# A change to a kernel

A Trainium2 kernel in Tile. Each change is traced through the code before it is run; then its result is given, and at the end why.

## The inputs

From the reference program:

~~~python
D_MODEL = 1024
BATCH = 1
SEQ = 2048
DEPTH = 1
N_MIXERS = 4
EXPAND = 2
EXP_WIDTH = EXPAND * D_MODEL
CHUNK = 128
GM_HEADS = 8
GM_HEAD_DIM = EXP_WIDTH // GM_HEADS
CONV_WIDTH = 31
SHORT_CONV_WIDTH = 3
POOL_WINDOWS = (2, 4, 8, 16)
POOL_GROUP = EXP_WIDTH // len(POOL_WINDOWS)
EPS = 1e-6
N_GM = (DEPTH + 3) // N_MIXERS
N_CV = (DEPTH + 2) // N_MIXERS
N_SC = (DEPTH + 1) // N_MIXERS
N_PL = DEPTH // N_MIXERS
kernel_name = "hybrid_interleaved_conv_pool_gmlp_encoder"
_first_inputs = setup_inputs
_narrow_inputs = setup_inputs
~~~

The reference program's inputs, by name, type and shape:

~~~text
x: float32 [1, 2048, 1024]
c: float32 [1, 1024]
norm_g: float32 [1, 1024]
ada_w: float32 [1, 1024, 3072]
ada_b: float32 [1, 3072]
gm_w_in: float32 [1, 1024, 6144]
gm_ln_g: float32 [1, 2048]
gm_ln_b: float32 [1, 2048]
gm_sp_w: float32 [1, 8, 128, 128]
gm_sp_b: float32 [1, 8, 128]
gm_w_out: float32 [1, 2048, 1024]
cv_w_in: float32 [0, 1024, 6144]
cv_dw_w: float32 [0, 31, 2048]
cv_dw_b: float32 [0, 2048]
cv_ln_g: float32 [0, 2048]
cv_ln_b: float32 [0, 2048]
cv_w_out: float32 [0, 2048, 1024]
sc_w_in: float32 [0, 1024, 8192]
sc_conv_w: float32 [0, 3, 2048]
sc_w_out: float32 [0, 2048, 1024]
pl_w_in: float32 [0, 1024, 4096]
pl_w: float32 [0, 4, 512, 512]
pl_b: float32 [0, 4, 512]
pl_scale: float32 [0, 2048]
pl_w_out: float32 [0, 2048, 1024]
final_g: float32 [1024]
~~~

## The kernel

This version passes the check below. Parts that the changes do not touch are left out, as marked.

~~~python
from contextlib import ExitStack
from functools import partial
import concourse.bass as bass
import concourse.tile as tile
from concourse import mybir
from concourse.masks import make_identity
from concourse._compat import with_exitstack
F32 = mybir.dt.float32
F32R = mybir.dt.float32r
BF16 = mybir.dt.bfloat16
AF = mybir.ActivationFunctionType
ALU = mybir.AluOpType
PSUM = bass.MemoryType.PSUM
DRAM = bass.MemoryType.DRAM
P = 128
EPS = 1e-6
@with_exitstack
def kernel_body(
    ctx: ExitStack,
    tc: tile.TileContext,
    x: bass.AP,
    c: bass.AP,
# ... lines 23 to 33 left out
):
    nc = tc.nc
    T, D = x.shape
    E = w_out.shape[0]
    H = sp_w.shape[0]
    NB = 2
    TB = T // NB
    HT = TB // 2
    NCH = TB // P
    KD = D // P
    KH = KD // 2
    KE = E // P
    FU = E // H
    FB = 512
    NDB = D // FB
    NF = 2
    NP = 5
    const = ctx.enter_context(tc.tile_pool(name="const", bufs=1))
    spool = ctx.enter_context(tc.tile_pool(name="spool", bufs=1))
    wraw = ctx.enter_context(tc.tile_pool(name="wraw", bufs=1))
    whp = ctx.enter_context(tc.tile_pool(name="whp", bufs=4))
    wlp = ctx.enter_context(tc.tile_pool(name="wlp", bufs=4))
    stat = ctx.enter_context(tc.tile_pool(name="stat", bufs=1, side="right"))
    small = ctx.enter_context(tc.tile_pool(name="small", bufs=2, side="right"))
    cp = ctx.enter_context(tc.tile_pool(name="cp", bufs=15, side="right"))
    acc = ctx.enter_context(tc.tile_pool(name="acc", bufs=6, space=PSUM))
    aux = ctx.enter_context(tc.tile_pool(name="aux", bufs=2, space=PSUM))
    dram = ctx.enter_context(tc.tile_pool(name="dram", bufs=1, space=DRAM))
    def acc_bank(name):
        return acc.tile([P, 512], F32, tag="acc", name=name)
    def aux_bank(name):
        return aux.tile([P, 512], F32, tag="aux", name=name)
    A11, A12, A22, S1, S2, S3, S4 = range(7)
    v_dram = [dram.tile([P, NCH, FB], F32, name=f"v_dram{j}") for j in range(H // 2)]
    g_dram = [
        [dram.tile([P, 2, NB, HT], F32, name=f"g_dram{i}_{j}") for j in range(H // 2)]
        for i in range(7)
    ]
    h_dram = dram.tile([P, KD, TB], F32, name="h_dram")
    hs_dram = {
        i: [dram.tile([P, HT], F32, name=f"hs_dram{i}_{k}") for k in range(KH)]
        for i in range(3, 7)
    }
    c1_dram = [dram.tile([P, HT], F32, name=f"c1_dram{i}") for i in range(4 + NP)]
    c11_dram = [dram.tile([P, HT], F32, name=f"c11_dram{j}") for j in range(NP)]
    gate_dram = dram.tile([1, D], F32, name="gate_dram")
    addt_dram = dram.tile([P, KE, P], F32, name="addt_dram")
    mhalf = const.tile([P, NCH], F32, name="mhalf")
    mscale = const.tile([P, KD], F32, name="mscale")
    mshift = const.tile([P, KD], F32, name="mshift")
    c_act = const.tile([P, KD], F32, name="c_act")
    lm = const.tile([P, NCH], F32, name="lm")
    lr = const.tile([P, NCH], F32, name="lr")
    mv = const.tile([P, NCH, 2], F32, name="mv")
    lncols = const.tile([P, 2 * KE], F32, name="lncols")
    R_LG, R_LB = 0, KE
    nc.vector.memset(mhalf, -0.5)
    ident = const.tile([P, P], F32, name="ident")
    make_identity(nc, ident)
    ones = const.tile([P, P], F32, name="ones")
    nc.vector.memset(ones, 1.0)
    rows = const.tile([P, P], F32, name="rows")
    spT = const.tile([P, H, P], F32, name="spT")
    n_stat = NCH * (H // 2) * 6
    stats = stat.tile([P, n_stat + 16], F32, name="stats")[:, :n_stat].rearrange(
        "p (n i s) -> p n i s", n=NCH, s=6
    )
    ones_r = stat.tile([P, P], F32R, name="ones_r")
    nc.scalar.activation(ones_r, ones, AF.Copy)
    cols = stat.tile([P, 4 * KD], F32, name="cols")
    ssq = stat.tile([P, 44, 2], F32, name="ssq")
# ... lines 105 to 110 left out
    def rstd_of(ss, n, name):
        r = small.tile([P, n], F32, tag="rstd", name=name)
        m = small.tile([P, n], F32, tag="rstd_in", name=name + "_m")
        nc.vector.tensor_scalar(m, ss, 1.0 / D, EPS, op0=ALU.mult, op1=ALU.add)
        nc.gpsimd.tensor_tensor(r, m, mhalf[:, :n], op=ALU.pow)
        return r
    def normalize_steps(xt, name):
        sq = c_tile(f"sq_{name}", (P, D), BF16)
        ss = small.tile([P, 1], F32, tag="ss", name=f"ss_{name}")
        nc.scalar.activation(sq, xt, AF.Square, accum_out=ss)
        r = rstd_of(ss, 1, f"r_{name}")
        yield
        nc.vector.tensor_scalar(xt, xt, r, None, op0=ALU.mult)
        yield
    def normalize_x(xt, name):
        for _ in normalize_steps(xt, name):
            pass
    def split(hi, lo, src):
        nc.scalar.activation(hi, src, AF.Copy)
        nc.vector.tensor_tensor(lo, src, hi.bitcast(F32), op=ALU.subtract)
    def split_w(src, name, shape=(P, KH, P)):
        hi = whp.tile(list(shape), F32R, tag="hi", name=f"hi_{name}")
        lo = wlp.tile(list(shape), F32R, tag="lo", name=f"lo_{name}")
        split(hi, lo, src)
        return hi, lo
    def mm3(ps, sh, sl, mh, ml, first, last):
        nc.tensor.matmul(ps, lhsT=sh, rhs=mh, start=first, stop=False)
        nc.tensor.matmul(ps, lhsT=sh, rhs=ml, start=False, stop=False)
        nc.tensor.matmul(ps, lhsT=sl, rhs=mh, start=False, stop=last)
    def c_tile(name, shape=(P, HT), dt=F32):
        return cp.tile(list(shape), dt, tag="c", name=name)
    S = [[None] * KH for _ in range(7)]
    def s_slot(i, k, part, dt, name, shape=(P, HT)):
        return spool.tile(list(shape), dt, tag=f"s{part}{i}_{k}", name=name)
    def put(b, i, k, src):
        hi = s_slot(i, k, "h", F32R, f"sh_{b}_{i}_{k}")
        lo = s_slot(i, k, "l", F32R, f"sl_{b}_{i}_{k}")
        split(hi, lo, src)
        S[i][k] = (hi, lo)
    def strassen_sums(a11, a12, a21, a22, t3, t1, t2, t4, store):
        for i, t, p, q, o in (
            (S3, t3, a11, a21, ALU.subtract), (S1, t1, a21, a22, ALU.add),
            (S2, t2, t1, a11, ALU.subtract), (S4, t4, a12, t2, ALU.subtract),
        ):
            nc.vector.tensor_tensor(t, p, q, op=o)
            store(i, t)
    R_C, R_G, R_SH, R_SC, NR = 0, KD, 2 * KD, 3 * KD, 4 * KD
    def mod_load(pool, j):
        if j % 3 == 2:
            aw = pool.tile([P, 2, KD, P], F32, tag="aw", name=f"aw_{j}")
        else:
            aw = wraw.tile([P, 2, KD, P], F32, tag=f"raw{j % 3}", name=f"aw_{j}")
        for s in range(2):
            nc.sync.dma_start(aw[:, s], ada_v[:, :, s * D + j * P:s * D + (j + 1) * P])
        return aw
    def mod_sum(j, aw):
        am = s_slot(A22, j % KH, "hl"[j // KH], F32, f"am_{j}", (P, 2, 2, P))
        for k in range(KD):
            a, ck = am[:, k % 2], c_act[:, k:k + 1]
            if k < 2 and j:
                nc.scalar.activation(a, aw[:, :, k, :], AF.Copy, scale=ck)
            elif k < 2:
                nc.vector.tensor_scalar(a, aw[:, :, k, :], ck, None, op0=ALU.mult)
            else:
                nc.vector.scalar_tensor_tensor(a, aw[:, :, k, :], ck, a, op0=ALU.mult, op1=ALU.add)
            if k in (3, 5, 6):
                yield None
        nc.vector.tensor_tensor(am[:, 0], am[:, 0], am[:, 1], op=ALU.add)
        pm = aux_bank(f"pm_{j}")
        for s in (1, 0):
            nc.tensor.matmul(
                pm[:, s:s + 1], lhsT=am[:, 0, s, :], rhs=ones[:, 0:1], start=True, stop=True
            )
        yield pm
    def mod_cols(cols, j, pm):
        nc.vector.tensor_tensor(
            mscale[:, j:j + 1], pm[:, 1:2], cols[:, R_SC + j:R_SC + j + 1], op=ALU.add
        )
        nc.vector.tensor_scalar(
            mscale[:, j:j + 1], mscale[:, j:j + 1], 1.0, cols[:, R_G + j:R_G + j + 1],
            op0=ALU.add, op1=ALU.mult,
        )
        nc.vector.tensor_tensor(
            mshift[:, j:j + 1], pm[:, 0:1], cols[:, R_SH + j:R_SH + j + 1], op=ALU.add
        )
    def modulate(out, src, k):
        nc.scalar.activation(
            out, src, AF.Identity, bias=mshift[:, k:k + 1], scale=mscale[:, k:k + 1]
        )
    def load_half(pool, m):
        tiles = []
        for ch in range(HT // P):
            xt = pool.tile([P, D], F32, tag="x", name=f"x_{m}_{ch}", bufs=4)
            t0 = m * HT + ch * P
            nc.sync.dma_start(xt, x[t0:t0 + P, :])
            tiles.append(xt)
        return tiles
    def transpose_half(tiles, m, k, bank):
        ps = bank(f"psx_{m}_{k}")
        for ch, xt in enumerate(tiles):
            nc.tensor.transpose(ps[:, ch * P:(ch + 1) * P], xt[:, k * P:(k + 1) * P], ident)
        return ps
    def first_load(k):
        r = slice(k * P, (k + 1) * P)
        i = S1 if k < KH else S2
        wv = s_slot(i, k % KH, "h", F32, f"wfv_{k}")
        nc.sync.dma_start(wv, w_in[r, E:E + FB])
        wu = s_slot(i, k % KH, "l", F32, f"wfu_{k}", (P, NF, P))
        nc.sync.dma_start(
            wu, w_in[r, 0:NF * FU].rearrange("p (j f) -> p j f", f=FU)[:, :, 0:P]
        )
        return wv, wu
    def first_split(k, raws):
        return split_w(raws[0], f"wfv_{k}", (P, FB)), split_w(raws[1], f"wfu_{k}", (P, NF, P))
    class Unit:
        def __init__(self, b, kind, j):
            self.b, self.kind, self.j = b, kind, j
            self.name = f"{b}_{kind}_{j}"
            self.c11 = self.c12 = self.u2 = self.raw = None
            self.saved = b == 0 and kind == "u" and j < NP
            self.func = AF.Silu if kind == "z" else AF.Gelu_apprx_tanh
        def load(self):
            tag = "raw0" if self.kind == "u" else "raw1"
            raw = wraw.tile([P, KD, FU], F32, tag=tag, name=f"raw_{self.name}")
            nc.sync.dma_start(raw, wq[self.kind][:, :, self.j * FU:(self.j + 1) * FU])
            self.raw = raw
            self.b11, self.b12 = raw[:, 0:KH, 0:P], raw[:, 0:KH, P:FU]
            self.b21, self.b22 = raw[:, KH:KD, 0:P], raw[:, KH:KD, P:FU]
        def prod(self, i, w, name):
            hi, lo = w
            ps = acc_bank(f"{name}_{self.name}")
            for k in range(KH):
                mm3(ps, hi[:, k, :], lo[:, k, :], *S[i][k], k == 0, k == KH - 1)
            return ps
        def tile(self, name):
            return c_tile(f"{name}_{self.name}")
        def finish(self, t):
            nc.scalar.activation(t, t, self.func)
        def add(self, ps, t, out=None):
            nc.vector.tensor_tensor(t if out is None else out, ps, t, op=ALU.add)
        def first(self, ps1, ps2):
            if ps2 is None:
                self.c1 = self.tile("c1")
                nc.scalar.activation(self.c1, ps1, AF.Copy)
                nc.sync.dma_start(c1_dram[4 + self.j], self.c1)
            else:
                t = self.tile("c11")
                self.add(ps2, self.c1, t)
                self.finish(t)
                nc.sync.dma_start(c11_dram[self.j], t)
        def ahead_load(self):
            c0 = self.j * FU
            self.ahead = []
            for r in range(2):
                t = c_tile(f"wa_{r}_{self.name}", (P, KH, P))
                nc.sync.dma_start(t, wq["u"][:, r * KH:(r + 1) * KH, c0:c0 + P])
                self.ahead.append(t)
        def weights(self, p, k=0):
            def sub(t, s):
                nc.vector.tensor_tensor(t, s, t, op=ALU.subtract)
            n = f"{p}_{self.name}"
            if self.saved and p in ("p1", "p2"):
                return split_w(self.ahead[p == "p2"], n)
            if p == "p1":
                return split_w(self.b11, n)
            sub(self.b11, self.b12 if p == "p5" else self.b22)
            w = split_w(self.b11, n)
            if p == "p6":
                sub(self.b11, self.b21)
                sub(self.b12, self.b22)
            return w
        def multiply(self, p, k, w):
            if self.saved and p == "p1":
                self.first(self.prod(A11, w, p), None)
            elif self.saved and p == "p2":
                self.first(None, self.prod(A12, w, p))
            elif p == "p1":
                self.p1(w)
            elif p == "p5":
                self.p5(w)
            else:
                self.p6(w)
        def p1(self, w=None):
            self.c1 = self.tile("c1")
            if self.saved:
                nc.sync.dma_start(self.c1, c1_dram[4 + self.j])
            else:
                ps = self.prod(A11, w or self.weights("p1"), "p1")
                nc.scalar.activation(self.c1, ps, AF.Copy)
        def p5(self, w=None):
            self.ps5 = self.prod(S1, w or self.weights("p5"), "p5")
        def p6(self, w=None):
            ps = self.prod(S2, w or self.weights("p6"), "p6")
            self.u2 = self.c1 if self.saved else self.tile("u2")
            self.u4 = self.tile("u4")
            self.add(ps, self.c1, self.u2)
            self.add(self.ps5, self.u2, self.u4)
        def p3(self):
            w = split_w(self.b22, f"b22_{self.name}")
            ps = self.prod(S4, w, "p3")
            self.c12 = self.tile("c12")
            self.add(ps, self.u4, self.c12)
            self.finish(self.c12)
        def p7(self):
            w = split_w(self.b12, f"t3_{self.name}")
            ps = self.prod(S3, w, "p7")
            self.c22 = self.tile("c22") if self.c12 is None else self.u4
            self.add(ps, self.u4, self.c22)
            self.finish(self.c22)
            self.add(ps, self.u2)
        def p4(self):
            w = split_w(self.b11, f"t4_{self.name}")
            ps = self.prod(A22, w, "p4")
            self.add(ps, self.u2)
            self.finish(self.u2)
        def p2(self):
            if self.saved:
                self.c11 = self.tile("c11")
                nc.sync.dma_start(self.c11, c11_dram[self.j])
                return
            w = split_w(self.b21, f"b21_{self.name}")
            ps = self.prod(A12, w, "p2")
            self.c11 = self.c1
            self.add(ps, self.c1)
            self.finish(self.c11)
        def parts(self):
            return {(0, 0): self.c11, (0, 1): self.c12, (1, 0): self.u2, (1, 1): self.c22}
    class Group:
        LEFT = {"p1": A11, "p2": A12, "p5": S1, "p6": S2, "p3": S4, "p7": S3, "p4": A22}
        def __init__(self, b, g):
            self.b, self.g = b, g
            self.name = f"{b}_v_{g}"
            self.q, self.c1, self.u4, self.left = {}, {}, {}, {}
            self.spilled = b == 0 and g == 1
        def load(self, r, f, slot):
            pool = wraw if slot[0] == "r" else vp
            t = pool.tile([P, KH, FB], F32, tag=slot, name=f"b{r}{f}_{self.name}", bufs=1)
            c0 = E + (2 * self.g + f) * FB
            nc.sync.dma_start(t, w_k[:, r * KH:(r + 1) * KH, c0:c0 + FB])
            self.q[r, f] = t
        def weights(self, p, k):
            def sub(t, s):
                nc.vector.tensor_tensor(t, s, t, op=ALU.subtract)
            b11, b12, b21, b22 = [
                self.q[rf][:, k] if rf in self.q else None
                for rf in ((0, 0), (0, 1), (1, 0), (1, 1))
            ]
            if p == "p5":
                sub(b11, b12)
            elif p == "p6":
                sub(b11, b22)
            elif p == "p3":
                sub(b12, b22)
            w = {"p2": b21, "p3": b22, "p7": b12}.get(p, b11)
            hl = split_w(w, f"{p}_{k}_{self.name}", (P, FB))
            if p == "p6":
                sub(b11, b21)
            return hl
# ... lines 369 to 382 left out
        def evict(self, p, ch, ps):
            def tile(name):
                return c_tile(f"{name}_{ch}_{self.name}", (P, FB))
            def add(t, s, o=None):
                nc.vector.tensor_tensor(t if o is None else o, t, s, op=ALU.add)
            if p == "p1":
                self.c1[ch] = tile("c1")
                nc.scalar.activation(self.c1[ch], ps, AF.Copy)
                if self.spilled:
                    nc.sync.dma_start(c1_dram[ch], self.c1[ch])
            elif p == "p2":
                t = tile("c11")
                add(self.c1[ch], ps, t)
                self.finish(0, 0, ch, t)
            elif p == "p5":
                self.u4[ch] = tile("u4")
                nc.scalar.activation(self.u4[ch], ps, AF.Copy)
            elif p == "p6":
                add(self.c1[ch], ps)
                add(self.u4[ch], self.c1[ch])
            elif p == "p3":
                t = tile("c12")
                add(self.u4[ch], ps, t)
                self.finish(0, 1, ch, t)
            elif p == "p7":
                add(self.u4[ch], ps)
                self.finish(1, 1, ch, self.u4[ch])
                add(self.c1[ch], ps)
            else:
                add(self.c1[ch], ps)
                self.finish(1, 0, ch, self.c1[ch])
        def finish(self, m, f, ch, t):
            i, n = 2 * self.g + f, m * (HT // P) + ch
            nc.scalar.activation(t, t, AF.Gelu_apprx_tanh)
            nc.vector.bn_stats(stats[:, n, i, :], t)
            nc.sync.dma_start(v_dram[i][:, n, :], t)
            self.left[n] = self.left.get(n, 2) - 1
            if self.g and not self.left[n]:
                nc.vector.bn_aggr(mv[:, n, :], stats[:, n])
    def project_v(seq, hook, right=()):
        steps = [
            (n, g, p, k)
            for n, (g, p) in enumerate(seq) for k in range(KH if isinstance(g, Group) else 1)
        ]
        right = list(right)
        for i, (n, g, p, k) in enumerate(steps):
            for _, g2, p2, k2 in steps[len(right):i + 4]:
                right.append(g2.weights(p2, k2))
            g.multiply(p, k, right[i])
            if i + 1 == len(steps) or steps[i + 1][0] > n:
                hook(n)
    def load_v(b, j, mv, lr):
        vt = vp.tile([P, NCH, FU], F32, tag=f"v{j % 2}", name=f"vn_{b}_{j}", bufs=1)
        nc.sync.dma_start(vt, v_dram[j // 2][:, :, j % 2 * FU:(j % 2 + 1) * FU])
        for ch in range(NCH):
            nc.scalar.activation(
                vt[:, ch, :], vt[:, ch, :], AF.Identity, bias=lm[:, ch:ch + 1],
                scale=lr[:, ch:ch + 1],
            )
        at = vp.tile([P, 2, P], F32, tag="at", name=f"at_{b}_{j}")
        nc.sync.dma_start(at, addt_dram[:, 2 * j:2 * j + 2, :])
        return vt, at
# ... lines 445 to 448 left out
        pm = (acc_bank if spare else aux_bank)(f"pmix_{n}")
# ... lines 450 to 465 left out
        def store(i, t):
            nc.sync.dma_start(g_dram[i][u.j // 2][:, u.j % 2, u.b], t)
# ... lines 468 to 475 left out
    def prepare_ln():
        lrows = c_tile("lrows", (P, P))
        nc.sync.dma_start(lrows[0:KE, :], ln_g.rearrange("o (k p) -> (o k) p", p=P))
        nc.sync.dma_start(lrows[KE:2 * KE, :], ln_b.rearrange("o (k p) -> (o k) p", p=P))
        yield
        ps = aux_bank("ps_lrows")
        nc.tensor.transpose(ps[:, :2 * KE], lrows[:2 * KE, :], ident[:2 * KE, :2 * KE])
        nc.vector.tensor_copy(lncols, ps[:, :2 * KE])
    def prepare_spatial(g):
# ... lines 485 to 492 left out
        ps = aux_bank(f"ps_sp_{g}")
# ... lines 494 to 499 left out
        ps = aux_bank(f"ps_rs_{g}")
        sum_rows(ps, spT[:, 4 * g:4 * g + 4, :].rearrange("p h q -> p (h q)"), f"rs_{g}")
        at = vp.tile([P, 4, 2, P], F32, tag="hx", name=f"addt_{g}", bufs=1)
# ... lines 503 to 513 left out
    def sum_rows(ps, src, name):
        hi, lo = c_tile(f"sh_{name}", dt=F32R), c_tile(f"sl_{name}", dt=F32R)
        split(hi, lo, src)
        for n, t in enumerate((hi, lo)):
            nc.tensor.matmul(ps, lhsT=ones_r, rhs=t, start=n == 0, stop=n == 1)
    def prepare_gate(n, gate_sum):
        k, db = divmod(n, NDB)
        sl = slice(db * FB, (db + 1) * FB)
        gw = c_tile(f"gw_{n}", (P, FB))
        nc.sync.dma_start(gw, ada_v[:, k, 2 * D + db * FB:2 * D + (db + 1) * FB])
        ck = c_act[:, k:k + 1]
        if k == 0:
            nc.vector.tensor_scalar(gate_sum[:, sl], gw, ck, None, op0=ALU.mult)
        else:
            nc.vector.scalar_tensor_tensor(
                gate_sum[:, sl], gw, ck, gate_sum[:, sl], op0=ALU.mult, op1=ALU.add
            )
    def finish_gate(gate_sum):
        for b in range(NDB):
            ps = aux_bank(f"ps_gate_{b}")
            sl = slice(b * FB, (b + 1) * FB)
            grow = c_tile(f"grow_{b}")
            nc.sync.dma_start(grow[0:1, :], ada_b[:, 2 * D + b * FB:2 * D + (b + 1) * FB])
            sum_rows(ps, gate_sum[:, sl], f"gate_{b}")
            nc.vector.tensor_tensor(grow[0:1, :], ps[0:1, :], grow[0:1, :], op=ALU.add)
            nc.sync.dma_start(gate_dram[:, sl], grow[0:1, :])
    def prepare_h(tp):
        xt = vp.tile([P, D], F32, tag="hx", name=f"x_1_{tp}", bufs=1)
        t0 = TB + tp * P
        nc.sync.dma_start(xt, x[t0:t0 + P, :])
        yield
        normalize_x(xt, f"1_{tp}")
        yield
        for i in range(KD // 4):
            ps = aux_bank(f"psh_{tp}_{i}")
            ht = c_tile(f"ht_{tp}_{i}", (P, 4, P))
            for kk in range(4):
                k = 4 * i + kk
                nc.tensor.transpose(ps[:, kk * P:(kk + 1) * P], xt[:, k * P:(k + 1) * P], ident)
            for kk in range(4):
                modulate(ht[:, kk, :], ps[:, kk * P:(kk + 1) * P], 4 * i + kk)
            nc.sync.dma_start(h_dram[:, 4 * i:4 * i + 4, tp * P:(tp + 1) * P], ht)
        yield
    def prepare_sums(k):
        t = []
        for r, kk in ((0, k), (0, k + KH), (1, k), (1, k + KH)):
            t.append(c_tile(f"hq_{kk}_{r}"))
            nc.sync.dma_start(t[-1], h_dram[:, kk, r * HT:(r + 1) * HT])
        t.append(c_tile(f"hq_{k}_s"))
        strassen_sums(
            *t[:4], t[4], t[2], t[0], t[1],
            lambda i, s: nc.sync.dma_start(hs_dram[i][k], s),
        )
    fresh = {}
    def refill(i):
        fresh[i] = []
        for k in range(KH):
            hi = s_slot(i, k, "h", F32R, f"sh_1_{i}_{k}")
            lo = s_slot(i, k, "l", F32R, f"sl_1_{i}_{k}")
            if i < S1:
                kk = k + (KH if i else 0)
                src = h_dram[:, kk, HT:] if i == A22 else h_dram[:, kk, :HT]
            else:
                src = hs_dram[i][k]
            raw = lo.bitcast(F32)
            nc.sync.dma_start(raw, src)
            fresh[i].append((hi, lo))
    def split_fresh(i):
        for k, (hi, lo) in enumerate(fresh.pop(i)):
            split(hi, lo, lo.bitcast(F32))
            S[i][k] = (hi, lo)
    def layer_norm():
        nc.vector.tensor_scalar(lm, mv[:, :, 1], EPS, None, op0=ALU.add)
        nc.gpsimd.tensor_tensor(lr, lm, mhalf, op=ALU.pow)
        nc.vector.tensor_scalar(lm, mv[:, :, 0], -1.0, None, op0=ALU.mult)
        nc.gpsimd.tensor_tensor(lm, lm, lr, op=ALU.mult)
    groups = [[Group(b, g) for g in range(2)] for b in range(NB)]
    units = [Unit(b, kind, j) for b in range(NB) for j in range(H) for kind in "uz"]
    NU = len(units) // NB
    with tc.tile_pool(name="start", bufs=1) as st:
        nc.sync.dma_start(rows[R_C:R_C + KD, :], c.rearrange("o (k p) -> (o k) p", p=P))
        nc.sync.dma_start(
            rows[R_G:R_G + KD, :], norm_g.rearrange("o (k p) -> (o k) p", p=P)
        )
        nc.sync.dma_start(
            rows[R_SH:R_SH + 2 * KD, :],
            ada_b[:, 0:2 * D].rearrange("o (k p) -> (o k) p", p=P),
        )
        ps_r = aux_bank("ps_rows")
        nc.tensor.transpose(ps_r[:, :NR], rows[:NR, :], ident[:NR, :NR])
        nc.scalar.activation(c_act, ps_r[:, R_C:R_C + KD], AF.Silu)
        nc.vector.tensor_copy(cols, ps_r[:, :NR])
        aws, wf, pm = {}, {}, {}
        for k in range(2):
            aws[k] = mod_load(st, k)
        xh = load_half(st, 0)
        for k in range(3):
            if k == 2:
                aws[k] = mod_load(st, k)
            wf[k] = first_load(k)
        a1, first = [], []
        firsts = [units[2 * j] for j in range(NF)]
        v0, v1 = groups[0]
        spun = acc_bank("spun")
        def spin(n):
            for _ in range(n):
                nc.tensor.matmul(spun[:, :P], lhsT=ident, rhs=ident, start=True, stop=True)
        def take_a1(k, ps=None):
            if ps is None:
                ps = transpose_half(xh, 0, k, aux_bank)
            t = s_slot(S4, k % KH, "hl"[k // KH], F32, f"a1_{k}")
            if k == 0:
                modulate(t, ps, k)
            elif k in (1, 3):
                nc.vector.tensor_copy(t, ps)
            else:
                nc.scalar.activation(t, ps, AF.Copy)
            a1.append(t)
        written = {mybir.EngineType.DVE, mybir.EngineType.Activation}
        with tc.manual_schedule(engines=written | {mybir.EngineType.PE}):
            spin(20)
            *_, pm[0] = mod_sum(0, aws[0])
            mod_cols(cols, 0, pm[0])
            sums = mod_sum(1, aws[1])
            psx = [acc_bank(f"psx_0_{k}") for k in range(5)]
            for ch, xt in enumerate(xh):
                spin((16, 3, 3, 0)[ch])
                norm = normalize_steps(xt, f"0_{ch}")
                next(norm)
                pm[1] = next(sums)
                next(norm)
                for k in range(5):
                    nc.tensor.transpose(
                        psx[k][:, ch * P:(ch + 1) * P], xt[:, k * P:(k + 1) * P], ident
                    )
            spin(6)
            ws = [first_split(k, wf[k]) for k in range(2)]
            for k in range(5):
                take_a1(k, psx[k])
                if k == 0:
                    put(0, A11, 0, a1[0])
        with tc.manual_schedule(engines=written):
            for k in range(KD):
                if k + 3 < KD:
                    aws[k + 3] = mod_load(st, k + 3)
                    wf[k + 3] = first_load(k + 3)
                if k == 4:
                    x2 = load_half(st, 1)
                    v1.load(0, 0, "raw0")
                    v1.load(1, 0, "raw1")
                if k + 2 < KD:
                    sums = mod_sum(k + 2, aws[k + 2])
                    if k < 4:
                        next(sums)
                if k:
                    modulate(a1[k], a1[k], k)
                i = A11 if k < KH else A12
                if k:
                    put(0, i, k % KH, a1[k])
                if k + 1 < KD:
                    mod_cols(cols, k + 1, pm[k + 1])
                if 0 < k < KH:
                    take_a1(KH + k)
                if k + 2 < KD:
                    *_, pm[k + 2] = sums
                if k == KH:
                    for ch in range(4):
                        v0.evict("p1", ch, first[ch])
                    for j in range(NF):
                        firsts[j].first(first[4 + j], None)
                if k % KH == 0:
                    first = [acc_bank(f"p{k // KH + 1}_{j}") for j in range(4 + NF)]
                sh, sl = S[i][k % KH]
                edges = k % KH == 0, k % KH == KH - 1
                for ch in range(4):
                    cs = slice(ch * P, (ch + 1) * P)
                    mm3(first[ch], sh[:, cs], sl[:, cs], *ws[k][0], *edges)
                for j in range(NF):
                    hi, lo = ws[k][1]
                    mm3(first[4 + j], hi[:, j], lo[:, j], sh, sl, *edges)
                if 0 < k < KD - 1:
                    ws.append(first_split(k + 1, wf[k + 1]))
        right = [v1.weights("p1", k) for k in range(2)]
        for ch in range(4):
            v0.evict("p2", ch, first[ch])
        units[4].ahead_load()
        for ch, xt in enumerate(x2):
            normalize_x(xt, f"0_{4 + ch}")
        for j in range(NF):
            firsts[j].first(None, first[4 + j])
        a21, a22 = [], []
        for k in range(KH):
            for kk, a, hl in ((k, a21, "h"), (k + KH, a22, "l")):
                ps = transpose_half(x2, 1, kk, aux_bank)
                a.append(s_slot(S3, k, hl, F32, f"a2_{kk}"))
                modulate(a[k], ps, kk)
            put(0, A22, k, a22[k])
    gp = ctx.enter_context(tc.tile_pool(name="gate", bufs=1))
    scope = ExitStack()
    vp = scope.enter_context(tc.tile_pool(name="vp", bufs=2))
    gate_sum = gp.tile([P, D], F32, tag="gate", name="gate_sum")
    heads, gate = {}, []
    def sums_0(n):
        sub = ALU.subtract
        for k in range(KH):
            a11, a12 = a1[k], a1[k + KH]
            if n == 0:
                nc.vector.tensor_tensor(a22[k], a21[k], a22[k], op=ALU.add)
                put(0, S1, k, a22[k])
            elif n == 1:
                nc.vector.tensor_tensor(a22[k], a22[k], a11, op=sub)
                put(0, S2, k, a22[k])
            elif n == 2:
                t = c_tile(f"st_{S4}_{k}")
                nc.vector.tensor_tensor(t, a12, a22[k], op=sub)
                nc.vector.tensor_tensor(a11, a11, a21[k], op=sub)
                put(0, S3, k, a11)
                put(0, S4, k, t)
    def preparations():
        ln = prepare_ln()
        next(ln)
        sp = [prepare_spatial(g) for g in range(2)]
        next(sp[0])
        yield
        next(ln, None)
        next(sp[0])
        next(sp[1])
        yield
        next(sp[0], None)
        next(sp[1])
        yield
        next(sp[1], None)
        hs = [prepare_h(tp) for tp in range(NCH)]
        next(hs[0])
# ... lines 748 to 780 left out
    def side(i):
        next(prep, None)
        if i in (6, 8, 10, 12):
            prepare_sums((6, 8, 10, 12).index(i))
        if 0 <= i - NU < KD:
            for db in range(NDB):
                prepare_gate(NDB * (i - NU) + db, gate_sum)
        elif i - NU == KD:
            finish_gate(gate_sum)
# ... lines 790 to 822 left out
    def project(i, u, rest):
        turn = i == NU - 1
        def change(i):
            if turn:
                refill(i)
        if i == len(units) - 1:
            gate.append(gp.tile([P, D], F32, tag="gate", name="gate"))
# ... lines 830 to 874 left out
    def mixed_hook(n):
        if mixed[n] in seq_0:
            hook_0(seq_0.index(mixed[n]))
        elif mixed[n] == (units[4], "p2"):
            sums_0(1)
# ... lines 880 to 895 left out
    op = ctx.enter_context(tc.tile_pool(name="out", bufs=1))
    fg = op.tile([P, D], F32, name="fg")
    nc.sync.dma_start(fg, final_g.rearrange("(o d) -> o d", o=1).broadcast_to([P, D]))
    rows = [(b, ch) for b in range(NB) for ch in range(HT // P)]
    halves = [slice(db * FB, (db + 1) * FB) for db in range(NDB)]
    order = [A11, S1, S2, S3, A22, S4, A12]
    NS = len(order) * H
    NT = 4
    def q_slot(i, n, name, dt=F32):
        return s_slot(i, n // 2, "hl"[n % 2], dt, name)
    def w_load(i, r, f, k):
        t = q_slot(i, k, f"w_{r}{f}_{k}")
        r0 = k * FU + r * P
        nc.sync.dma_start(t, w_out[r0:r0 + P, halves[f]])
        return t
    def w_gate(t, f):
        nc.vector.tensor_tensor(t, t, gate[0][:, halves[f]], op=ALU.mult)
    def g_load(n):
        t = wraw.tile([P, 2, NB, HT], F32, tag=f"raw{n // 2 % 2}", name=f"gr_{n}")
        nc.sync.dma_start(t, g_dram[order[n // H]][n % H // 2])
        return t
    b11 = [w_load(A11, 0, 0, k) for k in range(2)]
    raws = {0: g_load(0)}
    b11 += [w_load(A11, 0, 0, k) for k in range(2, H)]
    b12, b22, b21 = [], [], []
    def weights(n):
        p, k = divmod(n, H)
        sub = ALU.subtract
        if p == 0:
            w = b11[k]
            w_gate(w, 0)
        elif p == 1:
            w = b11[k]
            w_gate(b12[k], 1)
            nc.vector.tensor_tensor(w, b12[k], w, op=sub)
        elif p == 2:
            w = b11[k]
            w_gate(b22[k], 1)
            nc.vector.tensor_tensor(w, b22[k], w, op=sub)
        elif p == 3:
            w = b12[k]
            nc.vector.tensor_tensor(w, b22[k], w, op=sub)
        elif p == 4:
            w = b11[k]
            w_gate(b21[k], 0)
            nc.vector.tensor_tensor(w, b21[k], w, op=sub)
        else:
            w = b22[k] if p == 5 else b21[k]
        return split_w(w, f"o_{n}", (P, FB))
    def prepare(n):
        h = n - (NS - NT)
        if h < 0:
            raw = raws[n // 2][:, n % 2]
            gh = op.tile([P, NB, HT], F32R, tag="gh", name=f"gh_{n}", bufs=2)
            gl = op.tile([P, NB, HT], F32R, tag="gl", name=f"gl_{n}", bufs=2)
# ... lines 951 to 957 left out
    def hold(h):
        k = H - NT + h
        hls = []
        for b in range(NB):
            hi, lo = [
                q_slot((A11, S2)[h // 2], h % 2 * 4 + 2 * b + i, f"held_{h}_{b}_{i}", F32R)
                for i in range(2)
            ]
            nc.sync.dma_start(lo.bitcast(F32), g_dram[order[-1]][k // 2][:, k % 2, b])
            hls.append((hi, lo))
        return hls
    def out_mm(n, ps, b, ch, first, last, hs=slice(0, FB)):
        left, (hi, lo) = preps[n]
        cs = slice(ch * P, (ch + 1) * P)
        mm3(
            ps[:, hs], left[b][0][:, cs], left[b][1][:, cs], hi[:, hs], lo[:, hs],
            first, last,
        )
    def x_load(b, ch, m, f):
        t = c_tile(f"x_{b}_{ch}_{m}{f}")
        t0 = b * TB + m * HT + ch * P
        nc.sync.dma_start(t, x[t0:t0 + P, halves[f]])
        return t
    def to_out(t, b, ch, m, f):
        t0 = b * TB + m * HT + ch * P
        nc.sync.dma_start(out[t0:t0 + P, halves[f]], t)
    def plus(t, s):
        nc.vector.tensor_tensor(t, t, s, op=ALU.add)
    def square(t, m, b, ch, f):
        sq = c_tile(f"sq_{b}_{ch}_{m}{f}", (P, FB), BF16)
        nc.scalar.activation(sq, t, AF.Square, accum_out=ssq[:, 2 * (b * 4 + ch) + f, m:m + 1])
    def scale(ts, m, b, ch):
        n = f"{b}_{ch}_{m}"
        i = 2 * (b * 4 + ch)
        st = small.tile([P, 1], F32, tag="ss", name=f"sty_{n}")
        nc.vector.tensor_tensor(st, ssq[:, i, m:m + 1], ssq[:, i + 1, m:m + 1], op=ALU.add)
        r = rstd_of(st, 1, f"ry_{n}")
        for f, t in enumerate(ts):
            nc.vector.scalar_tensor_tensor(
                t, t, r, fg[:, halves[f]], op0=ALU.mult, op1=ALU.mult
            )
            to_out(t, b, ch, m, f)
    c1, u2, u4, c22 = {}, {}, {}, {}
    late = {}
    def take(i, bk, name, ps):
        t = q_slot(i, rows.index(bk), f"{name}_{bk[0]}_{bk[1]}")
        nc.scalar.activation(t, ps, AF.Copy)
        return t
    def add_bank(bk, acc_t, ps):
        if rows.index(bk) % 2 == 0:
            plus(acc_t, ps)
        else:
            late[bk] = c_tile(f"late_{bk[0]}_{bk[1]}")
            nc.scalar.activation(late[bk], ps, AF.Copy)
    def add_late(bk, acc_t):
        if bk in late:
            plus(acc_t, late.pop(bk))
    def evict(p, bk):
        ps = po[bk]
        if p == 0:
            c1[bk] = take(S3, bk, "c1", ps)
        elif p == 1:
            u4[bk] = take(A12, bk, "u4", ps)
        elif p == 2:
            u2[bk] = q_slot(A22, rows.index(bk), f"u2_{bk[0]}_{bk[1]}")
            if rows.index(bk) % 2 == 0:
                nc.vector.tensor_tensor(u2[bk], c1[bk], ps, op=ALU.add)
            else:
                nc.scalar.activation(u2[bk], ps, AF.Copy)
        elif p == 3:
            c22[bk] = take(S1, bk, "c22", ps)
        elif p == 4:
            add_bank(bk, u2[bk], ps)
        else:
            add_bank(bk, u4[bk], ps)
    def x_wanted(p):
        return {3: [(1, 0)], 4: [(1, 1), (0, 0)], 5: [(0, 1)]}.get(p, [])
# ... lines 1035 to 1059 left out
    preps, po, held = {}, {}, {}
    preps[0] = prepare(0)
    units[-1].p2()
    for _ in rest:
# ... lines 1064 to 1095 left out
    def rstd_mean(i, s, pre):
        m = small.tile([P, 1], F32, tag="rstd_in", name=f"my_{i}")
        nc.vector.tensor_scalar(m, s, 1.0 / D, pre, op0=ALU.mult, op1=ALU.add)
        r = small.tile([P, 1], F32, tag="rstd", name=f"ry_{i}")
        nc.gpsimd.tensor_tensor(r, m, mhalf[:, :1], op=ALU.pow)
        return r
    def times_fg(bk, hs):
        nc.vector.tensor_tensor(cf[bk][:, hs], c1[bk][:, hs], fg[:, hs], op=ALU.mult)
    def close(bk, r):
        nc.vector.tensor_scalar(cf[bk], cf[bk], r, None, op0=ALU.mult)
        to_out(cf[bk], *bk, 0, 0)
        t = u4[bk]
        nc.scalar.activation(t, t, AF.Copy, scale=r)
        to_out(t, *bk, 0, 1)
    def close_last(bk, r):
        b, ch = bk
        t0 = b * TB + ch * P
        t, cut = u4[bk], slice(0, FB // 2)
        rest = slice(FB // 2, FB)
        nc.vector.tensor_scalar(cf[bk], cf[bk], r, None, op0=ALU.mult)
        nc.scalar.activation(t[:, cut], t[:, cut], AF.Copy, scale=r)
        to_out(cf[bk], *bk, 0, 0)
        nc.vector.tensor_scalar(t[:, rest], t[:, rest], r, None, op0=ALU.mult)
        to_out(t, *bk, 0, 1)
    closing, cf = None, {}
    with tc.manual_schedule(engines={mybir.EngineType.DVE}):
# ... lines 1122 to 1148 left out
_INS = [
# ... lines 1150 to 1152 left out
def kernel(**inputs):
# ... lines 1154 to 1160 left out
    for name in _INS:
# ... lines 1162 to 1166 left out
        args.append(
            nc.dram_tensor(
# ... lines 1169 to 1171 left out
    shape = arrays["in_x_dram"].shape
    args.append(
        nc.dram_tensor("out_dram", shape, _mybir.dt.float32, kind="ExternalOutput").ap()
# ... lines 1175 to 1180 left out
~~~

## The check

Each version is built for the chip and then run in the instruction-level simulator with its race detector on. The run must end, and the outputs must be finite and agree with the reference within bounds. A version can fail by a data race, a semaphore race, a deadlock, NaN or inf, wrong values, a read of memory that it has not written, or a refusal by the build. The simulator fills memory that was never written with NaN and refuses most reads of bytes that still belong to an earlier tile. Tile gives a tile its slot at its first write; tiles of one tag take their slots in the order in which the code first writes them, while other ready work may be reordered; a deadlock over slots is found when the kernel is built. The race detector takes semaphore waits and drains, with what follows from them, as order. Queue order serves between TensorE's matmuls and transposes, except in the row-tile case below; on another engine it does not order a compute instruction's write after an earlier compute instruction's read, whatever the distance. It also counts as data races, when nothing orders them, two engines on one PSUM bank and 32-partition quadrant, reads included; two matmuls from different row tiles of one tiling mode into one bank and quadrant; and two Pool instructions in which different Q7 cores both read or both write the same 16 partitions, the cores being counted from each operand's start partition. A wait on an engine's compute instruction covers its earlier compute instructions. Most reads of SBUF or PSUM bytes last written under another tensor's name are refused, padding included.

## Change 1, to the kernel above

~~~diff
--- before.py
+++ after.py
@@ -163,35 +163,33 @@
         for s in range(2):
             nc.sync.dma_start(aw[:, s], ada_v[:, :, s * D + j * P:s * D + (j + 1) * P])
         return aw
-    def mod_sum(j, aw):
-        am = s_slot(A22, j % KH, "hl"[j // KH], F32, f"am_{j}", (P, 2, 2, P))
-        for k in range(KD):
-            a, ck = am[:, k % 2], c_act[:, k:k + 1]
-            if k < 2 and j:
-                nc.scalar.activation(a, aw[:, :, k, :], AF.Copy, scale=ck)
-            elif k < 2:
-                nc.vector.tensor_scalar(a, aw[:, :, k, :], ck, None, op0=ALU.mult)
-            else:
-                nc.vector.scalar_tensor_tensor(a, aw[:, :, k, :], ck, a, op0=ALU.mult, op1=ALU.add)
-            if k in (3, 5, 6):
-                yield None
-        nc.vector.tensor_tensor(am[:, 0], am[:, 0], am[:, 1], op=ALU.add)
+    def mod_tile(j):
+        return s_slot(A22, j % KH, "hl"[j // KH], F32, f"am_{j}", (P, 2, P))
+    def mod_begin(j, aw, am):
+        ck = c_act[:, 0:1]
+        if j == 1:
+            nc.vector.tensor_scalar(am, aw[:, :, 0, :], ck, None, op0=ALU.mult)
+        else:
+            nc.scalar.activation(am, aw[:, :, 0, :], AF.Copy, scale=ck)
+    def mod_add(aw, am, ks):
+        for k in ks:
+            nc.vector.scalar_tensor_tensor(
+                am, aw[:, :, k, :], c_act[:, k:k + 1], am, op0=ALU.mult, op1=ALU.add
+            )
+    def mod_column(j, am):
         pm = aux_bank(f"pm_{j}")
         for s in (1, 0):
             nc.tensor.matmul(
-                pm[:, s:s + 1], lhsT=am[:, 0, s, :], rhs=ones[:, 0:1], start=True, stop=True
+                pm[:, s:s + 1], lhsT=am[:, s, :], rhs=ones[:, 0:1], start=True, stop=True
             )
-        yield pm
+        return pm
     def mod_cols(cols, j, pm):
-        nc.vector.tensor_tensor(
-            mscale[:, j:j + 1], pm[:, 1:2], cols[:, R_SC + j:R_SC + j + 1], op=ALU.add
+        nc.vector.tensor_scalar(
+            mscale[:, j:j + 1], pm[:, 1:2], cols[:, R_SC + j:R_SC + j + 1],
+            cols[:, R_G + j:R_G + j + 1], op0=ALU.add, op1=ALU.mult,
         )
-        nc.vector.tensor_scalar(
-            mscale[:, j:j + 1], mscale[:, j:j + 1], 1.0, cols[:, R_G + j:R_G + j + 1],
-            op0=ALU.add, op1=ALU.mult,
-        )
-        nc.vector.tensor_tensor(
-            mshift[:, j:j + 1], pm[:, 0:1], cols[:, R_SH + j:R_SH + j + 1], op=ALU.add
+        nc.scalar.activation(
+            mshift[:, j:j + 1], pm[:, 0:1], AF.Identity, bias=cols[:, R_SH + j:R_SH + j + 1]
         )
     def modulate(out, src, k):
         nc.scalar.activation(
@@ -220,8 +218,16 @@
             wu, w_in[r, 0:NF * FU].rearrange("p (j f) -> p j f", f=FU)[:, :, 0:P]
         )
         return wv, wu
-    def first_split(k, raws):
-        return split_w(raws[0], f"wfv_{k}", (P, FB)), split_w(raws[1], f"wfu_{k}", (P, NF, P))
+    def first_upper(k, raws):
+        ws = []
+        for raw, shape, name in zip(raws, ((P, FB), (P, NF, P)), ("wfv", "wfu")):
+            hi = whp.tile(list(shape), F32R, tag="hi", name=f"hi_{name}_{k}")
+            lo = wlp.tile(list(shape), F32R, tag="lo", name=f"lo_{name}_{k}")
+            nc.scalar.activation(hi, raw, AF.Copy)
+            ws.append((hi, lo))
+        return ws
+    def first_lower(w, raw):
+        nc.vector.tensor_tensor(w[1], raw, w[0].bitcast(F32), op=ALU.subtract)
     class Unit:
         def __init__(self, b, kind, j):
             self.b, self.kind, self.j = b, kind, j
@@ -591,68 +597,111 @@
     units = [Unit(b, kind, j) for b in range(NB) for j in range(H) for kind in "uz"]
     NU = len(units) // NB
     with tc.tile_pool(name="start", bufs=1) as st:
+        aws, wf, pm, am = {}, {}, {}, {}
+        aws[0] = mod_load(st, 0)
         nc.sync.dma_start(rows[R_C:R_C + KD, :], c.rearrange("o (k p) -> (o k) p", p=P))
-        nc.sync.dma_start(
-            rows[R_G:R_G + KD, :], norm_g.rearrange("o (k p) -> (o k) p", p=P)
-        )
         nc.sync.dma_start(
             rows[R_SH:R_SH + 2 * KD, :],
             ada_b[:, 0:2 * D].rearrange("o (k p) -> (o k) p", p=P),
         )
-        ps_r = aux_bank("ps_rows")
-        nc.tensor.transpose(ps_r[:, :NR], rows[:NR, :], ident[:NR, :NR])
-        nc.scalar.activation(c_act, ps_r[:, R_C:R_C + KD], AF.Silu)
-        nc.vector.tensor_copy(cols, ps_r[:, :NR])
-        aws, wf, pm = {}, {}, {}
-        for k in range(2):
+        nc.sync.dma_start(
+            rows[R_G:R_G + KD, :], norm_g.rearrange("o (k p) -> (o k) p", p=P)
+        )
+        xh = load_half(st, 0)
+        wf[0] = first_load(0)
+        for k in (1, 2):
             aws[k] = mod_load(st, k)
-        xh = load_half(st, 0)
-        for k in range(3):
-            if k == 2:
-                aws[k] = mod_load(st, k)
             wf[k] = first_load(k)
-        a1, first = [], []
+        a1, first, ws = [], [], {}
         firsts = [units[2 * j] for j in range(NF)]
         v0, v1 = groups[0]
         spun = acc_bank("spun")
-        def spin(n):
+        def spin(n, spun=spun):
             for _ in range(n):
                 nc.tensor.matmul(spun[:, :P], lhsT=ident, rhs=ident, start=True, stop=True)
-        def take_a1(k, ps=None):
-            if ps is None:
-                ps = transpose_half(xh, 0, k, aux_bank)
-            t = s_slot(S4, k % KH, "hl"[k // KH], F32, f"a1_{k}")
-            if k == 0:
-                modulate(t, ps, k)
-            elif k in (1, 3):
-                nc.vector.tensor_copy(t, ps)
+        def a1_tile(k):
+            a1.append(s_slot(S4, k % KH, "hl"[k // KH], F32, f"a1_{k}"))
+            return a1[k]
+        def upper(k):
+            if k:
+                modulate(a1[k], a1[k], k)
             else:
-                nc.scalar.activation(t, ps, AF.Copy)
-            a1.append(t)
-        written = {mybir.EngineType.DVE, mybir.EngineType.Activation}
-        with tc.manual_schedule(engines=written | {mybir.EngineType.PE}):
-            spin(20)
-            *_, pm[0] = mod_sum(0, aws[0])
+                modulate(a1_tile(0), psx[0], 0)
+            i, kk = (A11 if k < KH else A12), k % KH
+            hi, lo = [s_slot(i, kk, p, F32R, f"s{p}_0_{i}_{kk}") for p in "hl"]
+            S[i][kk] = (hi, lo)
+            nc.scalar.activation(hi, a1[k], AF.Copy)
+        def lower(k):
+            hi, lo = S[A11 if k < KH else A12][k % KH]
+            nc.vector.tensor_tensor(lo, a1[k], hi.bitcast(F32), op=ALU.subtract)
+        def products(k):
+            sh, sl = S[A11 if k < KH else A12][k % KH]
+            edges = k % KH == 0, k % KH == KH - 1
+            mm = []
+            for ch in range(4):
+                cs = slice(ch * P, (ch + 1) * P)
+                hi, lo = ws[k][0]
+                mm += [(first[ch], sh[:, cs], hi), (first[ch], sh[:, cs], lo),
+                       (first[ch], sl[:, cs], hi)]
+            for j in range(NF):
+                hi, lo = ws[k][1]
+                ps = first[4 + j]
+                mm += [(ps, hi[:, j], sh), (ps, hi[:, j], sl), (ps, lo[:, j], sh)]
+            for n, (ps, left, right) in enumerate(mm):
+                nc.tensor.matmul(
+                    ps, lhsT=left, rhs=right, start=edges[0] and n % 3 == 0,
+                    stop=edges[1] and n % 3 == 2,
+                )
+                yield
+        def some(steps, n):
+            for _ in range(n):
+                next(steps, None)
+        engines = {
+            mybir.EngineType.DVE, mybir.EngineType.Activation, mybir.EngineType.PE
+        }
+        with tc.manual_schedule(engines=engines):
+            spin(6)
+            ps_r = aux_bank("ps_rows")
+            nc.tensor.transpose(ps_r[:, :NR], rows[:NR, :], ident[:NR, :NR])
+            nc.scalar.activation(c_act, ps_r[:, R_C:R_C + KD], AF.Silu)
+            nc.vector.tensor_copy(cols, ps_r[:, :NR])
+            nc.vector.tensor_scalar(
+                cols[:, R_SC:R_SC + KD], cols[:, R_SC:R_SC + KD], 1.0, None, op0=ALU.add
+            )
+            spin(13)
+            norm = [normalize_steps(xt, f"0_{ch}") for ch, xt in enumerate(xh)]
+            am[0] = mod_tile(0)
+            mod_begin(0, aws[0], am[0])
+            mod_add(aws[0], am[0], range(1, 5))
+            next(norm[0])
+            mod_add(aws[0], am[0], range(5, KD))
+            next(norm[0])
+            pm[0] = mod_column(0, am[0])
             mod_cols(cols, 0, pm[0])
-            sums = mod_sum(1, aws[1])
+            next(norm[1])
+            next(norm[1])
+            next(norm[2])
+            next(norm[2])
+            ws[0] = first_upper(0, wf[0])
+            first_lower(ws[0][0], wf[0][0])
+            next(norm[3])
+            first_lower(ws[0][1], wf[0][1])
+            next(norm[3])
             psx = [acc_bank(f"psx_0_{k}") for k in range(5)]
             for ch, xt in enumerate(xh):
-                spin((16, 3, 3, 0)[ch])
-                norm = normalize_steps(xt, f"0_{ch}")
-                next(norm)
-                pm[1] = next(sums)
-                next(norm)
+                spin((3, 5, 4, 3)[ch])
                 for k in range(5):
                     nc.tensor.transpose(
                         psx[k][:, ch * P:(ch + 1) * P], xt[:, k * P:(k + 1) * P], ident
                     )
             spin(6)
-            ws = [first_split(k, wf[k]) for k in range(2)]
-            for k in range(5):
-                take_a1(k, psx[k])
-                if k == 0:
-                    put(0, A11, 0, a1[0])
-        with tc.manual_schedule(engines=written):
+            upper(0)
+            am[1] = mod_tile(1)
+            mod_begin(1, aws[1], am[1])
+            mod_add(aws[1], am[1], range(1, 2))
+            lower(0)
+            for k in range(1, 5):
+                nc.scalar.activation(a1_tile(k), psx[k], AF.Copy)
             for k in range(KD):
                 if k + 3 < KD:
                     aws[k + 3] = mod_load(st, k + 3)
@@ -661,38 +710,40 @@
                     x2 = load_half(st, 1)
                     v1.load(0, 0, "raw0")
                     v1.load(1, 0, "raw1")
+                if k % KH == 0:
+                    first = [acc_bank(f"p{k // KH + 1}_{j}") for j in range(4 + NF)]
+                mm = products(k)
+                some(mm, 8 if k else 13)
+                if k + 1 < KD:
+                    mod_add(aws[k + 1], am[k + 1], range(4 if k else 2, KD))
+                    ws[k + 1] = first_upper(k + 1, wf[k + 1])
+                    first_lower(ws[k + 1][0], wf[k + 1][0])
+                    pm[k + 1] = mod_column(k + 1, am[k + 1])
                 if k + 2 < KD:
-                    sums = mod_sum(k + 2, aws[k + 2])
-                    if k < 4:
-                        next(sums)
-                if k:
-                    modulate(a1[k], a1[k], k)
-                i = A11 if k < KH else A12
-                if k:
-                    put(0, i, k % KH, a1[k])
+                    am[k + 2] = mod_tile(k + 2)
+                    mod_begin(k + 2, aws[k + 2], am[k + 2])
+                if 0 < k < KH:
+                    ps = transpose_half(xh, 0, KH + k, aux_bank)
+                for _ in mm:
+                    pass
                 if k + 1 < KD:
                     mod_cols(cols, k + 1, pm[k + 1])
+                    first_lower(ws[k + 1][1], wf[k + 1][1])
+                    if k == 0:
+                        spin(5, aux_bank("spun_1"))
+                if k + 2 < KD:
+                    mod_add(aws[k + 2], am[k + 2], range(1, 4))
+                if k + 1 < KD:
+                    upper(k + 1)
                 if 0 < k < KH:
-                    take_a1(KH + k)
-                if k + 2 < KD:
-                    *_, pm[k + 2] = sums
-                if k == KH:
+                    nc.scalar.activation(a1_tile(KH + k), ps, AF.Copy)
+                if k + 1 == KH:
                     for ch in range(4):
                         v0.evict("p1", ch, first[ch])
                     for j in range(NF):
                         firsts[j].first(first[4 + j], None)
-                if k % KH == 0:
-                    first = [acc_bank(f"p{k // KH + 1}_{j}") for j in range(4 + NF)]
-                sh, sl = S[i][k % KH]
-                edges = k % KH == 0, k % KH == KH - 1
-                for ch in range(4):
-                    cs = slice(ch * P, (ch + 1) * P)
-                    mm3(first[ch], sh[:, cs], sl[:, cs], *ws[k][0], *edges)
-                for j in range(NF):
-                    hi, lo = ws[k][1]
-                    mm3(first[4 + j], hi[:, j], lo[:, j], sh, sl, *edges)
-                if 0 < k < KD - 1:
-                    ws.append(first_split(k + 1, wf[k + 1]))
+                if k + 1 < KD:
+                    lower(k + 1)
         right = [v1.weights("p1", k) for k in range(2)]
         for ch in range(4):
             v0.evict("p2", ch, first[ch])
~~~

### Trace

1. The hunks, in order.
   - `mod_sum` becomes `mod_tile`, `mod_begin`, `mod_add`, `mod_column`. The `am` tile shrinks to (P,2,P) under the same `s{h,l}2_*` tags.
   - `mod_cols` becomes one DVE op for `mscale` and one ACT op for `mshift`, both from the `pm` bank.
   - `first_split` becomes `first_upper` (ACT) and `first_lower` (DVE), on tags `hi` and `lo`.
   - Start block: DMAs are reordered, `cols[:, R_SC..]` gains 1.0, and `take_a1`/`put` become `a1_tile`, `upper`, `lower`. A generator `products` issues the matmuls.
   - One `manual_schedule` over DVE, ACT and PE now spans everything up to the end of the `k` loop. Tags touched include `acc` (6 banks), `aux` (2), `raw0/raw1/aw`, and the `s*` slots.

2. `mod_*` counts. For `am[0]`, begin takes k=0, then ranges 1..4 and 5..7, all eight. For `am[1]`, begin and `range(1, 2)` come before the loop; at k=0 `range(4 if k else 2, KD)` gives 2..7. For `am[2]`, begin and `range(1, 4)` fall at k=0, then 4..7 at k=1. The last, `am[7]`, begins at k=5 and ends at k=6. Each sum is complete before its `mod_column`. The tile is 1 KiB in a slot of 2 KiB (the later `put` of A22 is [P,512] fp32). `lhsT=am[:, s, :]` is [P,P], so the shapes agree.

3. `mod_cols` algebra. The old form was (pm + sc + 1)·g. The new one is (pm + cols_SC)·g, with `cols_SC` raised by 1.0 once, after `tensor_copy(cols, ...)` and before any `mod_cols`. Within the printed lines only `mod_cols` reads these columns. Both scalars are fp32 [P,1], which satisfies the shared-dtype rule. `mshift` is Identity(pm + bias), the same sum.

4. Do DVE reading `pm[:, 1:2]` and ACT reading `pm[:, 0:1]` collide? The Trainium skill's PSUM page says two reading engines on one bank and quadrant raise an error even at disjoint columns. Nothing in the arithmetic orders the two. However, `pm` is a single Tile tensor, and Tile's bank tracker serializes any same-bank pair of two engines within a tensor. `ps_r`, read by ACT (`Silu`) and DVE (`tensor_copy`), falls under the same tracking. Manual order fixes only the sequence; dependencies are recorded per instruction. The question closes on that tracker.

   The two matmuls into `pm` both carry `start=True`. The second clears bits of the bank, not data, and nothing accumulates afterwards, so column 1 survives.

5. `first_upper`/`first_lower`. `zip` pairs (wfv, (P,FB)) and (wfu, (P,NF,P)), matching the raw tiles. At trip k, `ws[k+1]` takes 2 `hi` and 2 `lo` slots of 4. `ws[2]` at k=1 needs `ws[0]`, whose readers finish with `for _ in mm: pass` at k=0. In general `ws[k+1]` needs `ws[k-1]`, drained one trip earlier in written order. Both `lo` halves are written before use: `ws[0]` before the loop, `ws[k+1][1]` after `mod_cols` in trip k, and `products(k+1)` starts in trip k+1.

6. `a1` and S. `a1_tile(0)` occurs in `upper(0)`, then 1..4 are copied from `psx[1..4]`. Trips 1, 2, 3 append 5, 6, 7, so `return a1[k]` matches the list index. `upper(5)` runs at k=4, after `a1[5]` was copied at k=1. `modulate` at k+1 follows `mod_cols(k+1)` in the same trip. `lower(k+1)` ends the trip, so `S[..]` has hi and lo before `products(k+1)`. The in-place modulate leaves `a1` as `sums_0` expects it.

7. `products`. There are 12 entries for ch and 6 for j, 18 in all. `n % 3 == 0` is the first matmul of each bank and `n % 3 == 2` the last, since each bank owns exactly three consecutive entries. `start` holds only at k=0 and 4, `stop` at 3 and 7. The order hi·sh, hi·sl, lo·sh equals `mm3`. `first` and `ws` are looked up when the generator first runs, which is `some(mm, ...)`, after `first` is reassigned.

8. `acc` slots in manual PE order: could a first write wait on a later instruction? `spun` plus five `psx` fill the 6 banks. `first[0..5]` at k=0 need these released: `spun` ends at `spin(6)`, `psx[0]` at `upper(0)`, and `psx[1..4]` at the copies, all written earlier. At k=4 the six new banks need the p1 evictions, now placed at `if k + 1 == KH` in trip 3, before `first` is replaced. No forward wait arises.

9. `aux` slots: `ps_rows` A, `pm_0` B, `pm_1` A, `spun_1` B, `pm_2` A, `psx_0_5` B, `pm_3` A, `psx_0_6` B, `pm_4` A, `psx_0_7` B. `pm_1` needs the `cols` copy. `spun_1` needs `mod_cols(0)`. `pm_2` needs `mod_cols(1)` from trip 0. `psx_0_5` follows `spun_1` on PE alone. `psx_0_6` needs the `a1[5]` copy that ends trip 1. Each releaser precedes its taker in written order. `spun_1` is never read.

10. Loads. `aw_3` (raw0) at k=0 follows the last use of `aw_0`; `aw_4` (raw1) at k=1 follows `aw_1`, ended in trip 0; `aw_5` at k=2 follows `aw_2`, ended in trip 1. At k=4 `v1.load(0, 0, "raw0")` is written before the `aw_6` adds of trips 4 and 5, and raw1 waits for `aw_7`, finished in trip 6. Is that a cycle? These are SP DMAs, outside the manual engines, and their data is read only after the loop (`right = [...]`). No DMA that trips 5 to 7 need comes behind them: `aw_7`, `wf[7]` and `x2` are written ahead, and `x2` waits only for the `xh` transposes of trip 3. No engine inside the loop waits on them.

11. `normalize_steps` now runs chunk by chunk, two `next` each, ending at the second yield. Tags `ss`, `rstd`, `rstd_in` have 2 slots, and each tile is done before the one two chunks later. Four `sq` tiles fit in 15 `cp` slots. The Pool `pow` sits between the two DVE ops and depends only on earlier ones.

12. The transpose of `rows[:NR]` reads 32 rows; the three DMAs write 0..7, 16..31 and 8..15, so all are written. `ident` and `spin` use `make_identity` data written beforehand. Partly omitted bodies (`project`, `preparations`, `prepare`) do not appear in this diff; no printed line outside the block uses the removed names.

13. Weighing. No fault survived. The riskiest new access is ACT's read of `pm[:, 0:1]` beside DVE's read of `pm[:, 1:2]`, closed by Tile's serialization of two engines on one bank of a tensor. Next comes the single manual order over three engines, closed by every slot release in steps 5, 8 and 9 lying earlier in the code. The forecast is that the version passes.

Verdict before the run: it passes the check (chance of passing: 87 in 100).

### Result

The version passed the check. It also gave the right result on a Trainium2 chip.

## Why change 1 passed

A near version deadlocked:

~~~text
DeadlockException: Deadlock detected!
Tile p1_5_366 (needed by I-400, InstMatmult from kernel.py::651) is waiting for a slot of tag 'acc' of pool 'acc' (bufs=6); all of that tag's slots are held by p1_0_361, p1_1_362, p1_2_363, p1_3_364, p1_4_365, spun_210.
Tile hi_wfu_2_441 (needed by I-443, InstActivation from kernel.py::226) is waiting for a slot of tag 'hi' of pool 'whp' (bufs=4); all of that tag's slots are held by hi_wfu_0_278, hi_wfu_1_389, hi_wfv_1_386, hi_wfv_2_438.
Tile aw_6_537 (needed by I-538, InstDMACopy from kernel.py::164) is waiting for a slot of tag 'raw0' of pool 'wraw' (bufs=1); all of that tag's slots are held by aw_3_354.
[cut]
~~~

From that version to this one:

~~~diff
--- before.py
+++ after.py
@@ -617,5 +617,5 @@
         v0, v1 = groups[0]
         spun = acc_bank("spun")
-        def spin(n):
+        def spin(n, spun=spun):
             for _ in range(n):
                 nc.tensor.matmul(spun[:, :P], lhsT=ident, rhs=ident, start=True, stop=True)
@@ -731,5 +731,5 @@
                     first_lower(ws[k + 1][1], wf[k + 1][1])
                     if k == 0:
-                        spin(5)
+                        spin(5, aux_bank("spun_1"))
                 if k + 2 < KD:
                     mod_add(aws[k + 2], am[k + 2], range(1, 4))
~~~

The easiest place to break is the `acc` tag, with 6 slots. Before the loop, `spun` and five `psx` banks fill them. At k=0, `first = [acc_bank(...) ...]` asks for six more, so all six old banks must be released before `products(0)` can finish. The `psx` banks are released by `upper(0)` and the four copies. `spun` is released only after its last accessor, because Tile's release of a tile depends on all its accessors.

In the near version `spin(5)` at k=0 still wrote `spun`. PE order is fixed by `tc.manual_schedule(engines=engines)`, and that call stands after `for _ in mm: pass`, behind the matmuls into `first[5]`. The message shows exactly this: `p1_5_366` waits for an `acc` slot, and the six are held by `p1_0` to `p1_4` and `spun_210`. That spin waits behind the matmul that waits for its bank. The `hi_wfu_2_441` and `aw_6_537` waits are likely consequences of the stopped `products(0)`.

Here `spin(5, aux_bank("spun_1"))` uses an `aux` bank, so the last write to `spun` is the `spin(6)` before `upper(0)`. In `aux`, the slots `spun_1` and its successors need are released by earlier lines. The slot rule comes from the check's text and Tile's release; the cycle comes from the message.

The trace in hindsight. The forecast was right. Steps 8 and 9 decided it: step 8 has "`spun` ends at `spin(6)`", and step 9 places `spun_1` in `aux`; together they exclude the cycle the near version met. Step 13 ranks the shared `pm` bank first and this slot order second, though the near version broke on the slot order. The result settles step 4's doubt for this build: no bank conflict between the `pm` readers was reported, and the chip run gave the right result. It also settles step 10's doubt, since no cycle through `v1.load` or `x2` was found. Steps 3 and 12 speak only for the printed lines, and the pass shows that no left-out line broke them.

To carry over. When one manual order covers TensorE and a pool's slots are all taken, find the last access of each held tile, filler matmuls included, and where it and the first write that needs its slot are both on engines in that order, check that it stands before that write.
